# A change to a kernel

A Trainium2 kernel in raw Bass. Each change is traced through the code before it is run; then its result is given, and at the end why.

## The inputs

From the reference program:

~~~python
D_MODEL = 1024
BATCH = 1
SEQ = 512
DEPTH = 2
N_POOL_LAYERS = DEPTH // 2
N_ATTN_LAYERS = DEPTH - N_POOL_LAYERS
POOL_WINDOWS = (2, 4, 8, 16)
N_POOL_GROUPS = len(POOL_WINDOWS)
POOL_GROUP_DIM = D_MODEL // N_POOL_GROUPS
BRANCHES = ((128, 1), (512, 4), (2048, 16))
N_BRANCHES = len(BRANCHES)
HEAD_DIM = 64
N_HEADS = D_MODEL // HEAD_DIM
D_ATTN = N_HEADS * HEAD_DIM
ATTN_BLOCK = 128
D_FF = 2816
CONV_WIDTH = 3
EPS = 1e-6
ADA_SCALE = 0.5
CHUNK = 64
HEAD_DIM_2 = 128
MIX_WIDTH = D_MODEL
RET_WIDTH = MIX_WIDTH // 2
SB_WIDTH = MIX_WIDTH - RET_WIDTH
N_RET_HEADS = RET_WIDTH // HEAD_DIM_2
N_SB_HEADS = SB_WIDTH // HEAD_DIM_2
D_FF_2 = ((8 * D_MODEL // 3 + 255) // 256) * 256
SB_BLOCK = 128
ROPE_BASE = 10000.0
IN_WIDTHS = (RET_WIDTH, RET_WIDTH, RET_WIDTH, RET_WIDTH, SB_WIDTH, SB_WIDTH, SB_WIDTH)
IN_WIDTH = sum(IN_WIDTHS)
IN_SPLITS = tuple(int(c) for c in np.cumsum(IN_WIDTHS)[:-1])
_drawn_inputs = setup_inputs
def setup_inputs(seed=0):
    out = dict(first_inputs(seed))
    for name, value in second_inputs(seed + 1).items():
        if name != "x":
            out[name + "_2"] = value
    return out
def setup_inputs(seed=0):
    import zlib
    import numpy as np
    out = dict(_drawn_inputs(seed))
    spreads = {}
    factors = {'kv_norm_g': 4.282,
     'kv_ada_b': 5.988,
     'ffn_conv_b': 6.619,
     'ret_norm_g_2': 5.876,
     'sb_norm_g_2': 3.352,
     'norm2_g_2': 3.292,
     'final_g_2': 2.865}
    for name, (base, spread) in spreads.items():
        noise = np.random.default_rng([zlib.crc32(name.encode()), seed]).standard_normal(out[name].shape)
        drawn = base * np.exp(spread * noise) if base else spread * noise
        out[name] = __import__('jax').numpy.asarray(drawn.astype(out[name].dtype))
    for name, factor in factors.items():
        out[name] = (out[name] * factor).astype(out[name].dtype)
    return out
~~~

## The kernel

This version passes the check below. Parts that the changes do not touch are left out, as marked.

~~~python
import math
import numpy as np
import concourse.bass as bass
from concourse import mybir
F32 = mybir.dt.float32
F32R = mybir.dt.float32r
ALU = mybir.AluOpType
ACT = mybir.ActivationFunctionType
AX_X = mybir.AxisListType.X
D, S, F, KC, FC, HC = 1024, 512, 2816, 8, 22, 11
NEG = -1.0e30
EPS = 1e-6
SLOT = 2048
WSLOT = HC * 128
GRP = 5
PAIR_TILES = [("w_kv", 0, "k"), ("attn_w_q", 0, "q"), ("w_kv", 1, "k"), ("attn_w_q", 1, "q"), ("w_kv", 2, "k"),
              ("attn_w_q", 2, "q"), ("w_kv", 0, "v"), ("w_kv", 1, "v"), ("w_kv", 2, "v")]
HEADS = [(kind, x) for x in range(4) for kind in "sr"]
HEAD_TILES = {"r": (("k", 4), ("q", 0), ("v", 8), ("g", 12)), "s": (("k", 20), ("q", 16), ("v", 24))}
def plan():
    def ada(name, layer, first, blocks):
        return [("ada", first + i, [(name, layer, 0, KC, b, 1) for b in blocks[i:i + 2]])
                for i in range(0, len(blocks), 2)]
    def pairs(tiles):
        return [("main", None, tiles[i:i + 2]) for i in range(0, len(tiles), 2)]
    def mix(main, side, n=1):
        out, side = [], list(side)
        for m in main:
            out.append(m)
            out += side[:n]
            side = side[n:]
        return out, side
    def square(name, layer, blocks):
        return [(name, layer, 0, KC, n, 1) for n in blocks]
    def ffn(gate, up, down, layer):
        out = []
        for half in range(2):
            for j in range(half * HC, half * HC + HC):
                out.append(("main", None, [(gate[0], layer, 0, KC, gate[1] + j, 1),
                                           (up[0], layer, 0, KC, up[1] + j, 1)]))
            out += [("main", None, [(down, layer, half * HC, HC, n, 1)]) for n in range(8)]
        return out
# ... lines 43 to 71 left out
def words(tile):
    return tile[3] * tile[5] * 128
COLS = [("ada_b", 96), ("kv_ada_b", 16), ("norm1_g", 16), ("norm2_g", 16), ("pool_scale", 8),
        ("kv_norm_g", 8), ("final_g", 8), ("norm1_g_2", 16), ("norm2_g_2", 16), ("final_g_2", 8),
        ("ret_norm_g_2", 8), ("sb_norm_g_2", 8), ("ffn_conv_w", 132), ("ffn_conv_b", 44)]
COL = {}
NCOL = 0
# ... lines 79 to 81 left out
def slopes():
    def pow2(m):
        start = 2.0 ** (-(2.0 ** -(math.log2(m) - 3)))
        return [start ** (i + 1) for i in range(m)]
    s = np.asarray(pow2(32) + pow2(64)[0::2][:16], dtype=np.float32)
    return (-np.sort(-s)).reshape(3, 16)
# ... lines 88 to 114 left out
UNITS = plan()
USIZE = [sum(words(t) for t in u[2]) for u in UNITS]
UOFF = [0]
for _s in USIZE:
    UOFF.append(UOFF[-1] + 128 * _s)
TILES = [(u, j) for u, unit in enumerate(UNITS) if unit[0] == "main" for j in range(len(unit[2]))]
NTILE = len(TILES)
PLACE = [sum(1 for v in UNITS[:u] if v[0] == UNITS[u][0]) for u in range(len(UNITS))]
POOL0, FFN0, ATT0, WO0, FFN1, IN0, OUT0, FFN2, IN1, OUT1, FFN3 = (0, 17, 77, 149, 157, 217, 245, 253, 313, 341, 349)
BYDVE = 79
RES = {"pool": 0, FFN0: 8, WO0: 24, FFN1: 32, OUT0: 48, FFN2: 56, OUT1: 72, FFN3: 80}
POOLED = (3, 4, 5, 6, 7, 0, 1, 2)
GROUPS = (2, 3, 0, 1)
def mm_at(t):
    return t + 1 + (3 if t >= 7 else 0) + (3 if t >= 8 else 0)
def banks():
    every, n, of = (0, 1, 2, 3, 4, 5, 6), 0, {}
    def take(key, among=every):
        nonlocal n
        n += 1
        of[key] = among[n % len(among)]
# ... lines 136 to 141 left out
    for t in range(9, 17):
        take(t)
    take("norm1")
    for t in range(FFN0, ATT0):
        take(t)
    take("norm2")
    for t in range(ATT0, ATT0 + 3):
        take(t, (2, 3, 4))
    for t in range(ATT0 + 3, WO0):
        take(t, (0, 1))
    for t in range(WO0, WO0 + 3):
        take(t, (0, 1, 6))
    for t in range(WO0 + 3, FFN1):
        take(t, (2, 3, 4, 5, 7))
    take("norm3")
    for t in range(FFN1, IN0):
        take(t)
    for first, out, ffn, end in ((IN0, OUT0, FFN2, IN1), (IN1, OUT1, FFN3, NTILE)):
        for t in range(first, out):
            take(t, (0, 1))
        for t in range(out, out + 3):
            take(t, (0, 1, 3))
        for t in range(out + 3, ffn):
            take(t, (2, 4, 5, 6, 7))
        for t in range(ffn, end):
            take(t)
    take("last")
    return of
BANK = banks()
SL = slopes()
class Queue:
    def __init__(self, engine):
        self.engine, self.met = engine, {}
    def wait_ge(self, sem, value):
        if value > self.met.get(id(sem), 0):
            self.engine.wait_ge(sem, value)
            self.met[id(sem)] = value
class Core:
    def __init__(self, nc, stream, cd, colsd, xt, basd, attd, retd, out):
        self.nc = nc
        self.stream, self.cd, self.colsd, self.xt = stream, cd, colsd, xt
        self.basd, self.attd, self.retd, self.out = basd, attd, retd, out
        def at(name, offset, n, dt=F32):
            return nc.alloc_sbuf_tensor_at(name, [128, n], dt, offset=offset)
        self.XT = at("XT", 1152, 4096)
        self.H1H, self.H1L = at("H1H", 17536, 4096, F32R), at("H1L", 33920, 4096, F32R)
        self.RAW = [at(f"RAW{i}", 50304 + 8192 * i, SLOT) for i in range(2)]
        self.WH = [at(f"WH{i}", 66688 + 5632 * i, WSLOT, F32R) for i in range(3)]
        self.WL = [at(f"WL{i}", 83584 + 5632 * i, WSLOT, F32R) for i in range(3)]
        self.SS, self.SG = at("SS", 100480, 512), at("SG", 102528, 512)
        self.CO = at("CO", 104576, NCOL)
        self.MOD, self.AB, self.KON = at("MOD", 106176, 112), at("AB", 106624, 40), at("KON", 106784, 2)
        self.BAS, self.ONE128 = at("BAS", 106816, 576), at("ONES", 109120, 128)
        self.PS = [nc.alloc_psum_tensor(f"PS{i}", [128, 512], F32) for i in range(8)]
        self.AR = [at("AR0", 109632, SLOT), at("AR1", 117824, SLOT), at("AR2", 126016, SLOT)]
        self.COND = at("COND", 134208, 1024)
        early = {"SQ": [at(f"SQ{i}a", 138304 + 2048 * i, 512) for i in range(2)], "R": at("Ra", 142400, 512),
                 "T": [at(f"T{i}a", 144448 + 2048 * i, 512) for i in range(3)],
                 "V": [at(f"V{i}a", 150592 + 2048 * i, 512) for i in range(4)]}
        self.PH, self.PL = at("H2Ha", 158784, 4096, F32R), at("H2La", 175168, 4096, F32R)
        self.PU = [at(f"U{i}", 191552 + 2112 * i, 528) for i in range(2)]
        self.PV = [[at(f"V{j}{i}", 195776 + 4224 * i + 2112 * j, 528) for j in range(2)] for i in range(2)]
        self.AH, self.AL = at("H2Hb", 109632, 4096, F32R), at("H2Lb", 126016, 4096, F32R)
        self.ATT = at("ATT", 142400, 1152)
        self.QT = [at(f"QT{i}", 147008 + 6144 * i, 1536) for i in range(2)]
        self.KT = [at(f"KT{i}", 159296 + 6144 * i, 1536) for i in range(2)]
        self.VV = [at(f"VV{i}", 171584 + 6144 * i, 1536) for i in range(2)]
        self.OT, self.VF, self.STAT = at("OT", 183872, 4096), at("VF", 200256, 512), at("STAT", 202304, 16)
        self.AT = [at(f"T{i}b", 208512 + 2048 * i, 512) for i in range(3)]
        self.AV = [at(f"V{i}b", 214656 + 2048 * i, 512) for i in range(4)]
        self.SB = [at("SB0", 202368, 1536), at("SB1", 208512, 1536)]
        self.PT = [at("PT0", 214656, 1536), at("PT1", 220800, 1536)]
        late = {"SQ": [at(f"SQ{i}q", 109632 + 2048 * i, 512) for i in range(2)], "R": at("Rc", 113728, 512),
                "T": [at(f"T{i}c", 115776 + 2048 * i, 512) for i in range(3)],
                "V": [at(f"V{i}c", 121920 + 2048 * i, 512) for i in range(4)]}
        self.NORM = [early] * 3 + [late] * 6
        self.GH = [at("GHa", 158784, 5632, F32R), at("GHb", 130112, 5632, F32R)]
        self.GL = [at("GLa", 181312, 5632, F32R), at("GLb", 152640, 5632, F32R)]
        self.Y = [[at(f"Ya{i}", 203840 + 2048 * i, 512) for i in range(2)],
                  [at(f"Yb{i}", 175168 + 2048 * i, 512) for i in range(2)]]
        self.SI = [[at(f"SIa{i}", 207936 + 2048 * i, 512) for i in range(2)],
                   [at(f"SIb{i}", 179264 + 2048 * i, 512) for i in range(2)]]
        gh, gl = at("GHd", 113728, 5632, F32R), at("GLd", 136256, 5632, F32R)
        si = [at(f"SId{i}", 162880 + 2048 * i, 512) for i in range(2)]
        self.GH += [gh, gh]
        self.GL += [gl, gl]
        self.SI += [si, si]
        self.HH, self.HL = at("H2Hc", 113728, 4096, F32R), at("H2Lc", 130112, 4096, F32R)
        self.RT = at("RT", 146496, 3072)
        self.Q = [at(f"Q{i}", 158784 + 2048 * i, 512) for i in range(3)]
        self.K = [at(f"K{i}", 164928 + 2048 * i, 512) for i in range(3)]
        self.G = [at(f"G{i}", 171072 + 2048 * i, 512) for i in range(2)]
        self.W = [at(f"W{i}", 175168 + 2048 * i, 512) for i in range(3)]
        self.VR = at("VR", 181312, 512)
        self.TMP = {"k": at("TMP0", 183360, 512), "q": at("TMP1", 185408, 512)}
        self.AA, self.SPL = at("AA", 187456, 1280), at("SPL", 192576, 1280)
        self.SPH, self.SPO = at("SPH", 197696, 1280, F32R), at("SPO", 202816, 1280, F32R)
        self.KR = at("KR", 207936, 256, F32R)
        self.OB = [at(f"OB{i}", 208960 + 2048 * i, 512) for i in range(2)]
        self.OC = [at(f"OC{i}", 213056 + 2048 * i, 512) for i in range(2)]
        self.ONES = self.ONE128[:, :]
        self.IDENT, self.STRICT, self.MEANS = self.BAS[:, 0:128], self.BAS[:, 384:512], self.BAS[:, 512:576]
        self.ONE, self.EPSC = self.KON[:, 0:1], self.KON[:, 1:2]
        self.UNEGR, self.NONESR = self.KR[:, 0:128], self.KR[:, 128:256]
        self.COS, self.SIN = self.RT[:, 2048:2560], self.RT[:, 2560:3072]
        def sem(name):
            return nc.alloc_semaphore(name)
        self.raw, self.ara = [sem(f"raw{i}") for i in range(2)], [sem(f"ara{i}") for i in range(3)]
        self.d_c, self.d_co, self.d_bas, self.d_att, self.d_ret = (
            sem(n) for n in ("d_c", "d_co", "d_bas", "d_att", "d_ret"))
        self.d_x, self.d_out = [sem(f"d_x{i}") for i in range(2)], sem("d_out")
        self.kon, self.cond, self.ada, self.gain = sem("kon"), sem("cond"), sem("ada"), sem("gain")
        self.hi, self.lop, self.lod, self.mm = sem("hi"), sem("lop"), sem("lod"), sem("mm")
        self.sq, self.ssum, self.nmm, self.nln, self.nrs = (sem(n) for n in ("sq", "ssum", "nmm", "nln", "nrs"))
        self.sq2, self.ssum2, self.nmm2 = sem("sq2"), sem("ssum2"), sem("nmm2")
        self.nt, self.nv, self.nh, self.nld, self.nlp = (sem(n) for n in ("nt", "nv", "nh", "nld", "nlp"))
        self.res, self.xh, self.xl = sem("res"), sem("xh"), sem("xl")
        self.vstep, self.sstep, self.pstep = sem("vstep"), sem("sstep"), sem("pstep")
        self.pz, self.pu, self.p3, self.ph, self.pl, self.goh, self.gol = (
            sem(n) for n in ("pz", "pu", "p3", "ph", "pl", "goh", "gol"))
        self.ya, self.yc, self.sa, self.si, self.sp, self.gm, self.gh, self.gl = (
            sem(n) for n in ("ya", "yc", "sa", "si", "sp", "gm", "gh", "gl"))
        self.at, self.av1, self.ah1, self.ah0, self.av0, self.al0, self.al1 = (
            sem(n) for n in ("at", "av1", "ah1", "ah0", "av0", "al0", "al1"))
        self.qk, self.vf, self.vt, self.vv, self.s0, self.s1, self.b0, self.b4, self.ex, self.nd = (
            sem(n) for n in ("qk", "vf", "vt", "vv", "s0", "s1", "b0", "b4", "ex", "nd"))
        self.tr, self.pta, self.ptd, self.pv, self.ot, self.oh, self.olp, self.old = (
            sem(n) for n in ("tr", "pta", "ptd", "pv", "ot", "oh", "olp", "old"))
        self.t0, self.t1, self.t2, self.fac, self.xs = (sem(n) for n in ("t0", "t1", "t2", "fac", "xs"))
        self.kr, self.turn, self.tmp1, self.tmp2, self.rot, self.sinp, self.rq = (
            sem(n) for n in ("kr", "turn", "tmp1", "tmp2", "rot", "sinp", "rq"))
        self.sexp, self.mx, self.sqk, self.g0, self.vr, self.vrt, self.w = (sem(n) for n in ("sexp", "mx", "sqk", "g0", "vr", "vrt", "w"))
        self.zr, self.rd, self.ro, self.oo_r, self.rm, self.rc, self.rsq, self.gs = (
            sem(n) for n in ("zr", "rd", "ro", "oo_r", "rm", "rc", "rsq", "gs"))
        self.zs, self.abs, self.lnp, self.spl, self.zf, self.msk, self.sph, self.spo = (
            sem(n) for n in ("zs", "abs", "lnp", "spl", "zf", "msk", "sph", "spo"))
        self.lat, self.laf, self.wex, self.wst, self.so, self.oo_s, self.ssq = (
            sem(n) for n in ("lat", "laf", "wex", "wst", "so", "oo_s", "ssq"))
        self.fmm, self.fln, self.frs, self.fy, self.fg, self.fh, self.fl = (
            sem(n) for n in ("fmm", "fln", "frs", "fy", "fg", "fh", "fl"))
        self.gained, self.yd, self.yp = sem("gained"), sem("yd"), sem("yp")
    def xk(self, k):
        return chunk(self.XT, k)
    def cols(self, name, i, n=1):
        return self.CO[:, COL[name] + i:COL[name] + i + n]
    def mod(self, first, n=8):
        return self.MOD[:, first:first + n]
    def low(self, t):
        return (self.lop, t + 1) if t < BYDVE else (self.lod, t + 1 - BYDVE)
    def squared(self, v, k):
        if k == 0:
            return self.SS
        return self.NORM[v]["SQ"][1 if k == 7 or (v != 4 and k % 2 == 0) else 0]
def chunk(buf, k):
    return buf[:, 512 * k:512 * k + 512]
def plain(ap):
    return ap
def permuted(ap):
    return ap.rearrange("p (r j) -> p j r", r=4)
def natural(ap):
    return ap.rearrange("p (j r) -> p j r", r=4)
OFF, WID = (0, 512, 896, 1152), (512, 384, 256, 128)
SBK = ((2, 0), (3, 0), (4, 0), (3, 384))
LBK = ((5, 0), (6, 0), (7, 0), (6, 384))
def pe_program(c):
    nc, q = c.nc, Queue(c.nc.tensor)
    PS = c.PS
    free = {}
    def vacate(b):
        if b in free:
            q.wait_ge(*free[b])
    def mm(out, weights, moving, start, stop):
        return nc.tensor.matmul(out, weights, moving, start=start, stop=stop, skip_group_check=True)
    def three(b, t, o, hi, lo, first, last):
        wh, wl = c.WH[t % 3][:, o:o + 128], c.WL[t % 3][:, o:o + 128]
        mm(PS[b][:, :], wh, hi, first, False)
        mm(PS[b][:, :], wh, lo, False, False)
        return mm(PS[b][:, :], wl, hi, False, last)
    def gemm(t, H, L, ready, freed, mid=None):
        b, n = BANK[t], UNITS[TILES[t][0]][2][TILES[t][1]][3]
        q.wait_ge(*c.low(t))
        vacate(b)
        for k in range(n):
            if mid and k in (2, 4):
                mid(k)
            if ready:
                q.wait_ge(*ready(k))
            ins = three(b, t, 128 * k, chunk(H, k), chunk(L, k), k == 0, k == n - 1)
        ins.then_inc(c.mm, 1)
        free[b] = freed
# ... lines 332 to 349 left out
    def turn4(b, blocks, sem):
        for n, block in enumerate(blocks):
            ins = nc.tensor.transpose(PS[b][:, 128 * n:128 * n + 128], block, c.IDENT)
        ins.then_inc(sem, 1)
    def norm(v, b):
        q.wait_ge(c.kon, 1)
        q.wait_ge(c.ssum, 6 * v + 6)
        vacate(b)
        mm(PS[b][:, :], c.ONES, c.SS[:, :], True, False)
        q.wait_ge(c.sq, 8 * v + 8)
        mm(PS[b][:, :], c.ONES, c.squared(v, 7)[:, :], False, True).then_inc(c.nmm, 1)
        free[b] = (c.nln, v + 1)
    def normed(a):
        return lambda k: (c.nlp, 4 * a + k // 2 + 1) if k % 2 else (c.nld, 4 * a + k // 2 + 1)
    def split(first):
        return lambda k: (c.xl, first + k + 1)
# ... lines 366 to 397 left out
        def freed(j, up):
            if up:
                return (c.gm, 22 * f + j + 1)
            return (c.yc, 22 * f + j + 1) if f < 2 else (c.sa, 22 * (f - 2) + j + 1)
# ... lines 402 to 419 left out
    def turn_v(p, g):
        q.wait_ge(c.vf, 3 * p + g + 1)
        vacate(5)
        q.wait_ge(c.d_bas, 16)
        turn4(5, [c.VF[:, 128 * n:128 * n + 128] for n in range(4)], c.vt)
        free[5] = (c.vv, 3 * p + g + 1)
    def scores(p, r):
        i, u = p % 2, 4 * p + r
        QT, KT = c.QT[i], c.KT[i]
        q.wait_ge(c.qk, 6 * p + 6)
        for hh in range(2):
            po = slice(64 * hh, 64 * hh + 64)
            vacate(2 + hh)
            mm(PS[2 + hh][:, :], QT[po, 128 * r:128 * r + 128], KT[po, 0:512], True, True).then_inc(c.s0, 1)
            if hh == 0:
                vacate(4)
# ... lines 436 to 444 left out
    def turn_p(p, r, x):
        u = 4 * p + r
        b = 6 + (3 * u + x) % 2 if p < 7 else (7, 2, 3)[x]
        q.wait_ge(c.nd, 2 * u + 2)
        vacate(b)
        turn4(b, [c.SB[u % 2][:, 512 * x + 128 * n:512 * x + 128 * n + 128] for n in range(4)], c.tr)
        free[b] = (c.ptd, u + 1) if x == 1 else (c.pta, 2 * u + (x == 2) + 1)
    def values(p, r):
        u = 4 * p + r
        VV, PT = c.VV[p % 2], c.PT[u % 2]
# ... lines 455 to 473 left out
        def mid(k):
            if k == 2:
                if p and x == 0:
                    turn_v(p - 1, 2)
                if x in (7, 8):
                    turn_v(p, x - 7)
                if p and x in (0, 2, 4, 7):
                    turn_p(p - 1, {0: 0, 2: 1, 4: 2, 7: 3}[x], 2)
                if x == 7:
                    scores(p, 0)
                elif p and x in (0, 2, 5):
                    scores(p - 1, {0: 1, 2: 2, 5: 3}[x])
# ... lines 486 to 496 left out
    def tail(n):
        if n in (0, 9, 17):
            values(7, {0: 0, 9: 1, 17: 2}[n])
        elif n in (7, 15, 20):
            for third in range(3):
                turn_p(7, {7: 1, 15: 2, 20: 3}[n], third)
            if n == 20:
                values(7, 3)
        elif n in (8, 16):
            scores(7, {8: 2, 16: 3}[n])
    def ho(k):
        return (c.old if k % 2 else c.olp, k // 2 + 1)
# ... lines 509 to 513 left out
    def products(l, x, K, Q, done):
        for y in range(4):
            b, c0 = SBK[y]
            vacate(b)
            ins = mm(PS[b][:, c0:c0 + WID[y]], K[:, 128 * y:128 * y + 128], Q[:, 128 * y:512], c0 == 0, True)
        ins.then_inc(done, 1)
    def r1(l, x):
        h, n = 4 * l + x, (2 * x + 1) % 3
        q.wait_ge(c.rq, 2 * h + 2)
        products(l, x, c.K[n], c.Q[n], c.zr)
        for y in (0, 1, 2, 3):
            free[SBK[y][0]] = (c.rd, 4 * h + y + 1)
    def r2(l, x):
        h, n = 4 * l + x, 2 * x + 1
        vacate(5)
        q.wait_ge(c.w, 8 * l + n + 1)
        for y in range(4):
            q.wait_ge(c.rd, 4 * h + y + 1)
            ins = mm(PS[5][:, 128 * y:512], c.W[n % 3][:, 128 * y:128 * y + 128], c.AA[:, OFF[y]:OFF[y] + WID[y]],
                     y == 0, y == 3)
        ins.then_inc(c.ro, 1)
        free[5] = (c.oo_r, h + 1)
    def r3(l, x):
        h = 4 * l + x
        q.wait_ge(c.oo_r, h + 1)
        vacate(6)
        mm(PS[6][:, :], c.ONES, c.OB[1][:, :], True, True).then_inc(c.rm, 1)
        free[6] = (c.rc, h + 1)
    def s1(l, x):
        h, n = 4 * l + x, 2 * x % 3
        q.wait_ge(c.sqk, 2 * h + 2)
        products(l, x, c.K[n], c.Q[n], c.zs)
        for y in (0, 1, 2, 3):
            free[SBK[y][0]] = (c.zf, 4 * h + y + 1)
# ... lines 548 to 561 left out
    def s3(l, x):
        h, n = 4 * l + x, 2 * x
        vacate(2)
        q.wait_ge(c.w, 8 * l + n + 1)
        for y in range(4):
            q.wait_ge(c.wst, 4 * h + 4 - y)
            ins = mm(PS[2][:, 128 * y:512], c.W[n % 3][:, 128 * y:128 * y + 128], c.AA[:, OFF[y]:OFF[y] + WID[y]],
                     y == 0, y == 3)
        ins.then_inc(c.so, 1)
        free[2] = (c.oo_s, h + 1)
    def finish(l, x, r):
        n = 8 * l + 2 * x + r
        b = 6 if r else 7
        q.wait_ge(c.rsq if r else c.ssq, 4 * l + x + 1)
        vacate(b)
        mm(PS[b][:, :], c.ONES, c.OC[r][:, :], True, True).then_inc(c.fmm, 1)
        free[b] = (c.fln, n + 1)
    def turn_w(l, n):
        q.wait_ge(c.vr, 8 * l + n + 1)
        vacate(7)
        turn4(7, [c.VR[:, 128 * k:128 * k + 128] for k in range(4)], c.vrt)
        free[7] = (c.w, 8 * l + n + 1)
    def both():
        norm(4, 7)
        q.wait_ge(c.ssum2, 7)
        vacate(6)
        mm(PS[6][:, :], c.ONES, c.SG[:, :], True, True).then_inc(c.nmm2, 1)
        free[6] = (c.t0, 1)
    for l, first, out, f, ffn0 in ((0, IN0, OUT0, 2, FFN2), (1, IN1, OUT1, 3, FFN3)):
# ... lines 591 to 621 left out
        def mixed(k):
            return (c.fl, 8 * l + (2 * k + 2 if k < 4 else 2 * k - 7))
        def hook(n):
            if n == 3:
                finish(l, 3, 0)
                r2(l, 3)
            elif n == 9:
                r3(l, 3)
            elif n == 14:
                finish(l, 3, 1)
# ... lines 632 to 637 left out
def act_program(c):
    nc, q = c.nc, Queue(c.nc.scalar)
    PS = c.PS
    made = 0
    def table(name):
        nc.scalar.preload_act_table_set(name + "_and_others")
    def act(out, src, fn=ACT.Copy, **kw):
        return nc.scalar.activation(out, src, fn, **kw)
    def prep(t):
        nonlocal made
        while made <= min(t, NTILE - 1):
            u, j = TILES[made]
            o, n = sum(words(x) for x in UNITS[u][2][:j]), words(UNITS[u][2][j])
            q.wait_ge(c.raw[PLACE[u] % 2], 16 * (PLACE[u] // 2 + 1))
            if made >= 3:
                q.wait_ge(c.mm, mm_at(made - 3))
            act(c.WH[made % 3][:, 0:n], c.RAW[PLACE[u] % 2][:, o:o + n]).then_inc(c.hi, 1)
            made += 1
    def square(v, k, second=False):
# ... lines 657 to 671 left out
    def root(v, b, out):
        q.wait_ge(c.nmm, v + 1)
        q.wait_ge(c.kon, 1)
        act(out[:, :], PS[b][:, :], ACT.Ln, bias=c.EPSC, scale=1.0 / D).then_inc(c.nln, 1)
        q.wait_ge(c.nln, v + 1)
        act(out[:, :], out[:, :], ACT.Exp, scale=-0.5).then_inc(c.nrs, 1)
    def high(a, v, k, gains, shift):
        q.wait_ge(c.nt, 8 * a + k + 1)
        act(chunk(c.H1H, k), c.NORM[v]["T"][k % 3][:, :], ACT.Identity, scale=c.AB[:, gains + k:gains + k + 1],
            bias=c.mod(shift + k, 1)).then_inc(c.nh, 1)
    def split_x(k, gains, freed):
        q.wait_ge(c.mm, freed)
        act(chunk(c.H1H, k), c.xk(k), scale=gains[:, k:k + 1]).then_inc(c.xh, 1)
    table("silu")
    nc.scalar.dma_start(c.COND[:, :], c.cd.partition_broadcast(128)).then_inc(c.d_c, 16)
    q.wait_ge(c.d_c, 16)
    act(c.COND[:, :], c.COND[:, :], ACT.Silu).then_inc(c.cond, 1)
    table("natural_log_exp")
    for k in range(8):
# ... lines 691 to 699 left out
    def pooled(i):
        n = POOLED[i]
        b = n - 3 if i < 5 else BANK[4 + n]
        q.wait_ge(c.mm, 4 if i < 5 else mm_at(4 + n))
        q.wait_ge(c.pz, 1)
        q.wait_ge(c.p3, i - 1)
        act(c.PU[i % 2][:, 16:528], PS[b][:, :]).then_inc(c.pu, 1)
    def pooled_high(i):
        n = POOLED[i]
        q.wait_ge(c.p3, i + 1)
        act(chunk(c.PH, n), c.PV[i % 2][(n // 2 + 1) % 2][:, 16:528]).then_inc(c.ph, 1)
    pooled(0)
    pooled(1)
# ... lines 713 to 721 left out
    for d in range(2):
        prep(9 + d)
        for e, g in enumerate(GROUPS):
            n = 2 * g + d
            q.wait_ge(c.mm, mm_at(6 + d) + e + 1)
            act(chunk(c.H1H, n), PS[BANK["grp", d, g]][:, :], scale=c.cols("pool_scale", n)).then_inc(c.goh, 1)
    for n in range(8):
        prep(11 + n)
        q.wait_ge(c.res, RES["pool"] + n + 1)
        square(1, n)
    def ffn(f, t0, v=None, late=None, gains=None):
# ... lines 733 to 736 left out
        for half in range(2):
            for jj in range(HC):
# ... lines 739 to 741 left out
                SI = c.SI[f][i]
# ... lines 743 to 745 left out
                if f < 2:
                    q.wait_ge(c.mm, mm_at(ta))
                    q.wait_ge(c.gl, n - 2 if jj > 1 else 0)
                    act(c.Y[f][i][:, :], PS[BANK[ta]][:, :], ACT.Identity,
                        scale=c.cols("ffn_conv_w", f * 66 + 44 + j), bias=c.cols("ffn_conv_b", f * 22 + j)
                        ).then_inc(c.ya, 1)
                    q.wait_ge(c.yc, n)
                    act(SI[:, :], c.Y[f][i][:, :], ACT.Silu).then_inc(c.si, 1)
                else:
                    q.wait_ge(c.sa, n - 44)
                    act(SI[:, :], SI[:, :], ACT.Silu).then_inc(c.si, 1)
                prep(ta + 3)
                q.wait_ge(c.gm, n)
                if half and jj == 0:
                    q.wait_ge(c.mm, mm_at(t0 + 29))
                act(chunk(c.GH[f], jj), SI[:, :]).then_inc(c.gh, 1)
            if half:
                table("natural_log_exp")
# ... lines 764 to 787 left out
    for k in range(8):
        T = c.AT[k % 3][:, :]
        q.wait_ge(c.at, k + 1)
        act(permuted(chunk(c.AH, k)), T, ACT.Identity, scale=c.AB[:, 24 + k:25 + k], bias=c.mod(96 + k, 1)
            ).then_inc(c.ah1, 1)
        act(permuted(chunk(c.H1H, k)), T, ACT.Identity, scale=c.AB[:, 16 + k:17 + k], bias=c.mod(48 + k, 1)
            ).then_inc(c.ah0, 1)
# ... lines 795 to 800 left out
    def v_copy(p, g):
        q.wait_ge(c.vt, 3 * p + g + 1)
        q.wait_ge(c.pv, 4 * p - 4)
        act(chunk(c.VV[p % 2], g), PS[5][:, :]).then_inc(c.vv, 1)
    def exps(p, r):
        u = 4 * p + r
        for hh in range(2):
            z, o = 8 * (u % 2) + 4 * hh, 768 * hh
            sb = c.SB[u % 2][:, o:o + 768]
            q.wait_ge(c.mx, 2 * u + hh + 1)
            act(sb, sb, ACT.Exp, bias=c.STAT[:, z + 1:z + 2], scale=1.0, accum_out=c.STAT[:, z + 2:z + 3]
                ).then_inc(c.ex, 1)
    def p_copy(p, r, x):
        u = 4 * p + r
        b = 6 + (3 * u + x) % 2 if p < 7 else (7, 2, 3)[x]
        q.wait_ge(c.tr, 3 * u + x + 1)
        q.wait_ge(c.pv, u - 1)
        act(chunk(c.PT[u % 2], x), PS[b][:, :]).then_inc(c.pta, 1)
    def o_copy(p, r):
        q.wait_ge(c.pv, 4 * p + r + 1)
        act(c.OT[:, 512 * p + 128 * r:512 * p + 128 * r + 128], PS[5][:, 0:128]).then_inc(c.ot, 1)
    def out_high(k):
        q.wait_ge(c.ot, 4 * k + 4)
        q.wait_ge(c.mm, mm_at(ATT0 + 68))
        act(natural(chunk(c.H1H, k)), chunk(c.OT, k).rearrange("p (r j) -> p j r", r=4)).then_inc(c.oh, 1)
    for t in range(72):
        p, x = divmod(t, 9)
# ... lines 828 to 844 left out
        if what == "v":
            q.wait_ge(c.vt, 3 * p + g)
            act(c.VF[:, :], PS[BANK[ATT0 + t]][:, :]).then_inc(c.vf, 1)
        else:
            q.wait_ge(c.pv, 4 * p - 4)
# ... lines 850 to 884 left out
    def s1(h):
        q.wait_ge(c.zs, h + 1)
        q.wait_ge(c.ro, h)
        for y in range(4):
            b, c0 = SBK[y]
            act(c.AA[:, OFF[y]:OFF[y] + WID[y]], PS[b][:, c0:c0 + WID[y]], ACT.Abs).then_inc(c.abs, 1)
        for y in range(4):
            a = c.AA[:, OFF[y]:OFF[y] + WID[y]]
# ... lines 893 to 897 left out
        for y in range(4):
            q.wait_ge(c.msk, 4 * h + y + 1)
            act(c.SPH[:, OFF[y]:OFF[y] + WID[y]], c.SPL[:, OFF[y]:OFF[y] + WID[y]]).then_inc(c.sph, 1)
    def s2(h):
        for y in (3, 2, 1, 0):
            a = c.AA[:, OFF[y]:OFF[y] + WID[y]]
            q.wait_ge(c.laf, 4 * h + 4 - y)
            act(a, a, ACT.Exp).then_inc(c.wex, 1)
    def s3(h):
        q.wait_ge(c.so, h + 1)
        q.wait_ge(c.fl, 2 * h - 1)
        act(c.OB[0][:, :], PS[2][:, :]).then_inc(c.oo_s, 1)
        q.wait_ge(c.oo_s, h + 1)
        act(c.OC[0][:, :], c.OB[0][:, :], ACT.Square).then_inc(c.ssq, 1)
    def r2(h):
        q.wait_ge(c.ro, h + 1)
        q.wait_ge(c.fl, 2 * h)
        act(c.OB[1][:, :], PS[5][:, :]).then_inc(c.oo_r, 1)
    def r3(h):
        q.wait_ge(c.rc, h + 1)
        act(c.OC[1][:, :], c.OB[1][:, :], ACT.Square).then_inc(c.rsq, 1)
    def gate(h):
        table("silu")
        g = c.G[h % 2]
        q.wait_ge(c.g0, h + 1)
        act(g[:, :], g[:, :], ACT.Silu).then_inc(c.gs, 1)
        table("natural_log_exp")
    def finish(h, r):
        n = 2 * h + r
        OB, OC = c.OB[r], c.OC[r]
        q.wait_ge(c.fmm, n + 1)
        act(OC[:, :], PS[6 if r else 7][:, :], ACT.Ln, bias=c.EPSC, scale=1.0 / 128).then_inc(c.fln, 1)
        q.wait_ge(c.fln, n + 1)
        act(OC[:, :], OC[:, :], ACT.Exp, scale=-0.5).then_inc(c.frs, 1)
        q.wait_ge(c.fg if r else c.fy, h + 1 if r else n + 1)
        act(chunk(c.HH, h % 4 if r else 4 + h % 4), OB[:, :]).then_inc(c.fh, 1)
    def w_copy(l, n):
        q.wait_ge(c.vrt, 8 * l + n + 1)
        if n >= 3:
            q.wait_ge(c.so if n % 2 else c.ro, 4 * l + (n - 3) // 2 + 1)
        act(c.W[n % 3][:, :], PS[7][:, :]).then_inc(c.w, 1)
    def both():
        root(4, 7, c.SS)
        T = c.NORM[4]["SQ"][0][:, :]
        q.wait_ge(c.t1, 1)
        act(T, T, ACT.Ln, bias=c.EPSC, scale=1.0 / D).then_inc(c.sstep, 1)
        q.wait_ge(c.sstep, 1)
        act(T, T, ACT.Exp, scale=-0.5).then_inc(c.t2, 1)
    for l, first, out, f, ffn0 in ((0, IN0, OUT0, 2, FFN2), (1, IN1, OUT1, 3, FFN3)):
        prep(first + 2)
        q.wait_ge(c.mm, mm_at(first - 1))
        act(c.KR[:, :], c.BAS[:, 128:384]).then_inc(c.kr, 1)
        for t in range(28):
            x, ph = divmod(t, 7)
# ... lines 952 to 962 left out
            if t == 0:
                if l == 0:
                    both()
                else:
                    q.wait_ge(c.gl, 66)
                    q.wait_ge(c.sp, 22)
                    root(6, 7, c.SG)
# ... lines 970 to 1000 left out
        prep(ffn0 + 2)
        def late():
            q.wait_ge(c.g0, 4 * l + 4)
            root(5 + 2 * l, 7, c.SG)
            table("silu")
        ffn(f, ffn0, 6 + 2 * l, late, None if l else c.cols("norm1_g_2", 8, 8))
    q.wait_ge(c.gl, 88)
    q.wait_ge(c.sp, 44)
    root(8, BANK["last"], c.SG)
def dve_program(c):
    nc, q = c.nc, Queue(c.nc.vector)
    PS = c.PS
    made, unit, adas, steps = 0, 0, 0, 0
    def tt(out, a, b, op):
        return nc.vector.tensor_tensor(out, a, b, op)
    def stt(out, a, s, b, op0, op1):
        return nc.vector.scalar_tensor_tensor(out, a, s, b, op0, op1)
    def step(ins):
        nonlocal steps
        steps += 1
        ins.then_inc(c.vstep, 1)
        q.wait_ge(c.vstep, steps)
    def modulation(u):
        nonlocal adas
        AR, first = c.AR[adas % 3], UNITS[u][1]
# ... lines 1026 to 1049 left out
    def gains(n, first, name, i, scale, count=8):
        q.wait_ge(c.ada, adas)
        q.wait_ge(c.d_co, 16)
        stt(c.AB[:, first:first + count], c.mod(scale, count), 1.0, c.cols(name, i, count), ALU.add, ALU.mult
            ).then_inc(c.gain, 1)
        q.wait_ge(c.gain, n)
    def add_square(v, k):
        if k in (0, 7):
            return
        q.wait_ge(c.sq, 8 * v + k + 1)
        q.wait_ge(c.ssum, 6 * v + k - 1)
        tt(c.SS[:, :], c.SS[:, :], c.squared(v, k)[:, :], ALU.add).then_inc(c.ssum, 1)
    def scale(a, v, k, gains, shift):
        T, V = c.NORM[v]["T"][k % 3], c.NORM[v]["V"][k % 4]
        q.wait_ge(c.nrs, v + 1)
        q.wait_ge(c.nh, 8 * a + k - 2 if k >= 3 else 8 * a)
        tt(T[:, :], c.xk(k), c.NORM[v]["R"][:, :], ALU.mult).then_inc(c.nt, 1)
        q.wait_ge(c.nt, 8 * a + k + 1)
        q.wait_ge(c.nlp, 4 * a + (k - 4) // 2 + 1 if k >= 4 and k % 2 else 4 * a)
        q.wait_ge(c.nld, 4 * a + (k - 4) // 2 + 1 if k >= 4 and k % 2 == 0 else 4 * a)
        nc.vector.tensor_scalar(V[:, :], T[:, :], c.AB[:, gains + k:gains + k + 1], c.mod(shift + k, 1), ALU.mult,
                                ALU.add).then_inc(c.nv, 1)
    def low(a, v, k):
        if k % 2 == 0:
            q.wait_ge(c.nv, 8 * a + k + 1)
            q.wait_ge(c.nh, 8 * a + k + 1)
            tt(chunk(c.H1L, k), c.NORM[v]["V"][k % 4][:, :], chunk(c.H1H, k).bitcast(F32), ALU.subtract
               ).then_inc(c.nld, 1)
    def residual(first, n, t, gate=None):
        b = BANK[t]
        q.wait_ge(c.mm, mm_at(t))
        if gate is None:
            tt(c.xk(n), PS[b][:, :], c.xk(n), ALU.add).then_inc(c.res, 1)
        else:
            stt(c.xk(n), PS[b][:, :], c.mod(gate + n, 1), c.xk(n), ALU.mult, ALU.add).then_inc(c.res, 1)
        q.wait_ge(c.res, first + n + 1)
    def split_x(first, k, gains):
        q.wait_ge(c.xh, first + k + 1)
        stt(chunk(c.H1L, k), c.xk(k), gains[:, k:k + 1], chunk(c.H1H, k).bitcast(F32), ALU.mult, ALU.subtract
            ).then_inc(c.xl, 1)
# ... lines 1090 to 1106 left out
        u, V = c.PU[i % 2], c.PV[i % 2]
# ... lines 1108 to 1138 left out
    def ffn(f, t0, v=None, gate=None, gains=None):
# ... lines 1140 to 1143 left out
        for half in range(2):
            for jj in range(HC):
# ... lines 1146 to 1148 left out
                SI = c.SI[f][i]
                prep(ta + 2)
                if f < 2:
                    Y, P = c.Y[f][i], PS[BANK[ta]]
# ... lines 1153 to 1156 left out
                else:
                    q.wait_ge(c.mm, mm_at(ta))
                    q.wait_ge(c.nrs, 6 if f == 2 else 8)
                    tt(SI[:, :], PS[BANK[ta]][:, :], c.SG[:, :], ALU.mult).then_inc(c.sa, 1)
                prep(ta + 3)
                q.wait_ge(c.mm, mm_at(ta + 1))
                if f < 2:
                    q.wait_ge(c.si, n)
                else:
                    q.wait_ge(c.sp, n - 44)
                tt(SI[:, :], SI[:, :], PS[BANK[ta + 1]][:, :], ALU.mult).then_inc(c.gm, 1)
                q.wait_ge(c.gh, n)
                tt(chunk(c.GL[f], jj), SI[:, :], chunk(c.GH[f], jj).bitcast(F32), ALU.subtract).then_inc(c.gl, 1)
            for n in range(8):
                t = t0 + 30 * half + 22 + n
# ... lines 1172 to 1176 left out
                if f == 1 and n:
                    q.wait_ge(c.sq2, n + 1)
                    q.wait_ge(c.ssum2, n - 1)
                    tt(c.SG[:, :], c.SG[:, :], c.NORM[v]["SQ"][0 if n == 7 else 1][:, :], ALU.add).then_inc(c.ssum2, 1)
                if gains is not None:
                    split_x(16 * f - 16, n, gains)
# ... lines 1183 to 1194 left out
    def scale_kv(k):
        T = c.AT[k % 3]
        q.wait_ge(c.nrs, 3)
        q.wait_ge(c.mm, mm_at(ATT0 - 1))
        q.wait_ge(c.av0, k - 2)
        tt(T[:, :], c.xk(k), c.SG[:, :], ALU.mult).then_inc(c.at, 1)
        q.wait_ge(c.at, k + 1)
        q.wait_ge(c.al1, k - 1)
        nc.vector.tensor_scalar(c.AV[(2 * k + 1) % 4][:, :], T[:, :], c.AB[:, 24 + k:25 + k], c.mod(96 + k, 1),
                                ALU.mult, ALU.add).then_inc(c.av1, 1)
# ... lines 1205 to 1240 left out
    def weights(p, r):
        u = 4 * p + r
        for hh in range(2):
            z, o = 8 * (u % 2) + 4 * hh, 768 * hh
            sb = c.SB[u % 2][:, o:o + 768]
            q.wait_ge(c.ex, 2 * u + hh + 1)
            step(nc.vector.reciprocal(c.STAT[:, z + 3:z + 4], c.STAT[:, z + 2:z + 3]))
            nc.vector.tensor_scalar(sb, sb, c.STAT[:, z + 3:z + 4], None, ALU.mult).then_inc(c.nd, 1)
    def p_copy(p, r):
        u = 4 * p + r
        b = 6 + (3 * u + 1) % 2 if p < 7 else 2
        q.wait_ge(c.tr, 3 * u + 2)
        q.wait_ge(c.pv, u - 1)
        nc.vector.tensor_copy(chunk(c.PT[u % 2], 1), PS[b][:, :]).then_inc(c.ptd, 1)
    def out_low(k):
        q.wait_ge(c.oh, k + 1)
        tt(natural(chunk(c.H1L, k)), chunk(c.OT, k).rearrange("p (r j) -> p j r", r=4),
           natural(chunk(c.H1H, k).bitcast(F32)), ALU.subtract).then_inc(c.old, 1)
    for t in range(72):
        p, x = divmod(t, 9)
# ... lines 1261 to 1292 left out
    for k in range(8):
        if k < 7:
            scale(2, 3, k + 1, 32, 72)
        low(2, 3, k)
    tt(c.AB[:, 0:8], c.cols("final_g", 0, 8), c.cols("norm1_g_2", 0, 8), ALU.mult).then_inc(c.gain, 1)
    q.wait_ge(c.gain, 9)
    ffn(1, FFN1, 4, 88, c.AB[:, 0:8])
    prep(IN0 + 2)
    def both():
        T = c.NORM[4]["SQ"][0][:, :]
        q.wait_ge(c.nrs, 5)
        q.wait_ge(c.nmm2, 1)
        tt(T, c.SS[:, :], PS[6][:, :], ALU.mult).then_inc(c.t0, 1)
        q.wait_ge(c.t0, 1)
        tt(T, T, c.SS[:, :], ALU.mult).then_inc(c.t1, 1)
        q.wait_ge(c.t2, 1)
        tt(c.SG[:, :], T, c.SS[:, :], ALU.mult).then_inc(c.fac, 1)
    def s1(h):
        q.wait_ge(c.abs, 4 * h + 4)
# ... lines 1312 to 1321 left out
        for y in range(4):
            o = slice(OFF[y], OFF[y] + WID[y])
            q.wait_ge(c.sph, 4 * h + y + 1)
            tt(c.SPO[:, o], c.SPL[:, o], c.SPH[:, o].bitcast(F32), ALU.subtract).then_inc(c.spo, 1)
    def s2(h):
        for y in (3, 2, 1, 0):
            b, c0 = LBK[y]
            a = c.AA[:, OFF[y]:OFF[y] + WID[y]]
            q.wait_ge(c.lat, 4 * h + (3 if y == 3 else 4 - y))
            tt(a, a, PS[b][:, c0:c0 + WID[y]], ALU.add).then_inc(c.laf, 1)
            q.wait_ge(c.wex, 4 * h + 4 - y)
            tt(a[:, 0:128], a[:, 0:128], c.STRICT, ALU.mult).then_inc(c.wst, 1)
    def r1(h):
        q.wait_ge(c.zr, h + 1)
        q.wait_ge(c.d_ret, 16 * (h // 4 + 1))
        q.wait_ge(c.so, h + 1)
        for y in range(4):
            b, c0 = SBK[y]
            tt(c.AA[:, OFF[y]:OFF[y] + WID[y]], PS[b][:, c0:c0 + WID[y]],
               c.RT[:, 512 * (h % 4):512 * (h % 4) + WID[y]], ALU.mult).then_inc(c.rd, 1)
    def r3(h):
        q.wait_ge(c.rm, h + 1)
        stt(c.OB[1][:, :], PS[6][:, :], -1.0 / 128, c.OB[1][:, :], ALU.mult, ALU.add).then_inc(c.rc, 1)
    def finish(h, r):
        n = 2 * h + r
        OB, out = c.OB[r][:, :], h % 4 if r else 4 + h % 4
        q.wait_ge(c.frs, n + 1)
        stt(OB, OB, c.cols("ret_norm_g_2" if r else "sb_norm_g_2", h), c.OC[r][:, :], ALU.mult, ALU.mult
            ).then_inc(c.fy, 1)
        if r:
            q.wait_ge(c.fy, n + 1)
            q.wait_ge(c.gs, h + 1)
            tt(OB, OB, c.G[h % 2][:, :], ALU.mult).then_inc(c.fg, 1)
        q.wait_ge(c.fh, n + 1)
        tt(chunk(c.HL, out), OB, chunk(c.HH, out).bitcast(F32), ALU.subtract).then_inc(c.fl, 1)
    for l, first, out, f, ffn0 in ((0, IN0, OUT0, 2, FFN2), (1, IN1, OUT1, 3, FFN3)):
        for t in range(28):
# ... lines 1359 to 1375 left out
            P = PS[BANK[first + t]][:, :]
# ... lines 1377 to 1385 left out
            elif ph in (2, 5):
                q.wait_ge(c.vrt, 8 * l + n)
                tt(c.VR[:, :], P, c.SG[:, :], ALU.mult).then_inc(c.vr, 1)
            elif ph in (3, 4):
                q.wait_ge(c.tmp2, 2 * h + ph - 2)
                q.wait_ge(c.turn, l + 1)
                tt((c.K if ph == 3 else c.Q)[n % 3][:, :], P, c.COS, ALU.mult).then_inc(c.rot, 1)
            else:
                tt(c.G[h % 2][:, :], P, c.SG[:, :], ALU.mult).then_inc(c.g0, 1)
            if t == 0:
                q.wait_ge(c.d_ret, 16 * (l + 1))
                tt(c.COS, c.COS, c.SG[:, :], ALU.mult)
                tt(c.SIN, c.SIN, c.SG[:, :], ALU.mult).then_inc(c.turn, 1)
            if l == 0 and 1 <= t <= 8:
                stt(c.xk(t - 1), c.xk(t - 1), c.cols("final_g", t - 1), c.SS[:, :], ALU.mult, ALU.mult
# ... lines 1401 to 1417 left out
    for k in (0, 1, 3, 4, 6, 7):
        stt(c.xk(k), c.xk(k), c.cols("final_g_2", k), c.SG[:, :], ALU.mult, ALU.mult).then_inc(c.yd, 1)
def pool_program(c):
    nc, q = c.nc, Queue(c.nc.gpsimd)
    made = 0
    def tt(out, a, b, op):
        return nc.gpsimd.tensor_tensor(out, a, b, op)
    def prep(t):
        nonlocal made
        while made <= min(t, BYDVE - 1):
            u, j = TILES[made]
            o, n, i = sum(words(x) for x in UNITS[u][2][:j]), words(UNITS[u][2][j]), made % 3
            q.wait_ge(c.hi, made + 1)
            tt(c.WL[i][:, 0:n], c.RAW[PLACE[u] % 2][:, o:o + n], c.WH[i][:, 0:n].bitcast(F32), ALU.subtract
               ).then_inc(c.lop, 1)
            made += 1
    def low(a, v, k):
        q.wait_ge(c.nv, 8 * a + k + 1)
        q.wait_ge(c.nh, 8 * a + k + 1)
        tt(chunk(c.H1L, k), c.NORM[v]["V"][k % 4][:, :], chunk(c.H1H, k).bitcast(F32), ALU.subtract
           ).then_inc(c.nlp, 1)
# ... lines 1439 to 1445 left out
    def pooled_low(i):
        n = POOLED[i]
        q.wait_ge(c.ph, i + 1)
        tt(chunk(c.PL, n), c.PV[i % 2][(n // 2 + 1) % 2][:, 16:528], chunk(c.PH, n).bitcast(F32), ALU.subtract
           ).then_inc(c.pl, 1)
# ... lines 1451 to 1466 left out
    for k in (0, 2, 4, 6):
        q.wait_ge(c.oh, k + 1)
        tt(natural(chunk(c.H1L, k)), chunk(c.OT, k).rearrange("p (r j) -> p j r", r=4),
           natural(chunk(c.H1H, k).bitcast(F32)), ALU.subtract).then_inc(c.olp, 1)
    for k in (1, 3, 5, 7):
        low(2, 3, k)
    for l in range(2):
# ... lines 1474 to 1483 left out
        for n in range(22):
            SI = c.SI[2][n % HC % 2][:, :]
            q.wait_ge(c.si, 44 + 22 * l + n + 1)
            tt(SI, SI, c.SG[:, :], ALU.mult).then_inc(c.sp, 1)
    for n, k in enumerate((2, 5)):
# ... lines 1489 to 1493 left out
    def load(u):
        n, dst = PLACE[u], None
        if UNITS[u][0] == "ada":
            dst, sem = c.AR[n % 3], c.ara[n % 3]
            q.wait_ge(c.ada, n - 2)
        else:
            dst, sem = c.RAW[n % 2], c.raw[n % 2]
            if n >= 2:
                before = [t for t, (v, _) in enumerate(TILES) if PLACE[v] == n - 2][-1]
                q.wait_ge(*c.low(before))
        src = c.stream[UOFF[u]:UOFF[u + 1]].rearrange("(p n) -> p n", p=128)
        nc.sync.dma_start(dst[:, 0:USIZE[u]], src).then_inc(sem, 16)
# ... lines 1506 to 1512 left out
    after = {TILES[t][0]: t for t in (ATT0 + 5, IN0 + 5, IN1 + 5)}
# ... lines 1514 to 1530 left out
def program(nc, *arrays):
    c = Core(nc, *arrays)
    with nc.Block():
        sp_program(c)
        pe_program(c)
        act_program(c)
        dve_program(c)
        pool_program(c)
# ... lines 1539 to 1556 left out
def kernel(**inputs):
# ... lines 1558 to 1564 left out
    args = [nc.dram_tensor(n, a.shape, F32, kind="ExternalInput").ap() for n, a in arrays.items()]
    y = nc.dram_tensor("y", (D, S), F32, kind="ExternalOutput").ap()
# ... lines 1567 to 1570 left out
~~~

## The check

Each version is built for the chip and then run in the instruction-level simulator with its race detector on. The run must end, and the outputs must be finite and agree with the reference within bounds. A version can fail by a data race, a semaphore race, a deadlock, NaN or inf, wrong values, a read of memory that it has not written, or a refusal by the build. The simulator fills memory that was never written with NaN and refuses most reads of bytes that still belong to an earlier tile.

## Change 1, to the kernel above

~~~diff
--- before.py
+++ after.py
@@ -184,61 +184,61 @@
         def at(name, offset, n, dt=F32):
             return nc.alloc_sbuf_tensor_at(name, [128, n], dt, offset=offset)
         self.XT = at("XT", 1152, 4096)
-        self.H1H, self.H1L = at("H1H", 17536, 4096, F32R), at("H1L", 33920, 4096, F32R)
-        self.RAW = [at(f"RAW{i}", 50304 + 8192 * i, SLOT) for i in range(2)]
-        self.WH = [at(f"WH{i}", 66688 + 5632 * i, WSLOT, F32R) for i in range(3)]
-        self.WL = [at(f"WL{i}", 83584 + 5632 * i, WSLOT, F32R) for i in range(3)]
-        self.SS, self.SG = at("SS", 100480, 512), at("SG", 102528, 512)
-        self.CO = at("CO", 104576, NCOL)
-        self.MOD, self.AB, self.KON = at("MOD", 106176, 112), at("AB", 106624, 40), at("KON", 106784, 2)
-        self.BAS, self.ONE128 = at("BAS", 106816, 576), at("ONES", 109120, 128)
+        self.MOD, self.AB, self.KON = at("MOD", 17536, 112), at("AB", 17984, 40), at("KON", 18144, 2)
+        self.H1H, self.H1L = at("H1H", 18432, 4096, F32R), at("H1L", 35072, 4096, F32R)
+        self.RAW = [at(f"RAW{i}", 51456 + 8192 * i, SLOT) for i in range(2)]
+        self.WH = [at(f"WH{i}", 68096 + 5632 * i, WSLOT, F32R) for i in range(3)]
+        self.WL = [at(f"WL{i}", 84992 + 5632 * i, WSLOT, F32R) for i in range(3)]
+        self.SS, self.SG = at("SS", 101888, 512), at("SG", 103936, 512)
+        self.CO = at("CO", 105984, NCOL)
+        self.BAS, self.ONE128 = at("BAS", 107584, 576), at("ONES", 109888, 128)
         self.PS = [nc.alloc_psum_tensor(f"PS{i}", [128, 512], F32) for i in range(8)]
-        self.AR = [at("AR0", 109632, SLOT), at("AR1", 117824, SLOT), at("AR2", 126016, SLOT)]
-        self.COND = at("COND", 134208, 1024)
-        early = {"SQ": [at(f"SQ{i}a", 138304 + 2048 * i, 512) for i in range(2)], "R": at("Ra", 142400, 512),
-                 "T": [at(f"T{i}a", 144448 + 2048 * i, 512) for i in range(3)],
-                 "V": [at(f"V{i}a", 150592 + 2048 * i, 512) for i in range(4)]}
-        self.PH, self.PL = at("H2Ha", 158784, 4096, F32R), at("H2La", 175168, 4096, F32R)
-        self.PU = [at(f"U{i}", 191552 + 2112 * i, 528) for i in range(2)]
-        self.PV = [[at(f"V{j}{i}", 195776 + 4224 * i + 2112 * j, 528) for j in range(2)] for i in range(2)]
-        self.AH, self.AL = at("H2Hb", 109632, 4096, F32R), at("H2Lb", 126016, 4096, F32R)
-        self.ATT = at("ATT", 142400, 1152)
-        self.QT = [at(f"QT{i}", 147008 + 6144 * i, 1536) for i in range(2)]
-        self.KT = [at(f"KT{i}", 159296 + 6144 * i, 1536) for i in range(2)]
-        self.VV = [at(f"VV{i}", 171584 + 6144 * i, 1536) for i in range(2)]
-        self.OT, self.VF, self.STAT = at("OT", 183872, 4096), at("VF", 200256, 512), at("STAT", 202304, 16)
-        self.AT = [at(f"T{i}b", 208512 + 2048 * i, 512) for i in range(3)]
-        self.AV = [at(f"V{i}b", 214656 + 2048 * i, 512) for i in range(4)]
-        self.SB = [at("SB0", 202368, 1536), at("SB1", 208512, 1536)]
-        self.PT = [at("PT0", 214656, 1536), at("PT1", 220800, 1536)]
-        late = {"SQ": [at(f"SQ{i}q", 109632 + 2048 * i, 512) for i in range(2)], "R": at("Rc", 113728, 512),
-                "T": [at(f"T{i}c", 115776 + 2048 * i, 512) for i in range(3)],
-                "V": [at(f"V{i}c", 121920 + 2048 * i, 512) for i in range(4)]}
+        self.AR = [at(f"AR{i}", 110400 + 8192 * i, SLOT) for i in range(3)]
+        self.COND = at("COND", 134976, 1024)
+        early = {"SQ": [at(f"SQ{i}a", 139072 + 2048 * i, 512) for i in range(2)], "R": at("Ra", 143168, 512),
+                 "T": [at(f"T{i}a", 145216 + 2048 * i, 512) for i in range(3)],
+                 "V": [at(f"V{i}a", 151360 + 2048 * i, 512) for i in range(4)]}
+        self.PH, self.PL = at("H2Ha", 159584, 4096, F32R), at("H2La", 175968, 4096, F32R)
+        self.PU = [at(f"U{i}", 192384 + 2112 * i, 528) for i in range(2)]
+        self.PV = [[at(f"V{j}{i}", 196608 + 4224 * i + 2112 * j, 528) for j in range(2)] for i in range(2)]
+        self.AH, self.AL = at("H2Hb", 110592, 4096, F32R), at("H2Lb", 127488, 4096, F32R)
+        self.ATT = at("ATT", 143872, 1152)
+        self.QT = [at(f"QT{i}", 148480 + 6144 * i, 1536) for i in range(2)]
+        self.KT = [at(f"KT{i}", 160768 + 6144 * i, 1536) for i in range(2)]
+        self.VV = [at(f"VV{i}", 173056 + 6144 * i, 1536) for i in range(2)]
+        self.OT, self.VF, self.STAT = at("OT", 185344, 4096), at("VF", 201728, 512), at("STAT", 203776, 16)
+        self.AT = [at(f"T{i}b", 209984 + 2048 * i, 512) for i in range(3)]
+        self.AV = [at(f"V{i}b", 216128 + 2048 * i, 512) for i in range(4)]
+        self.SB = [at("SB0", 203840, 1536), at("SB1", 209984, 1536)]
+        self.PT = [at("PT0", 216128, 1536), at("PT1", 222272, 1536)]
+        late = {"SQ": [at(f"SQ{i}q", 110592 + 2048 * i, 512) for i in range(2)], "R": at("Rc", 114688, 512),
+                "T": [at(f"T{i}c", 116736 + 2048 * i, 512) for i in range(3)],
+                "V": [at(f"V{i}c", 122880 + 2048 * i, 512) for i in range(4)]}
         self.NORM = [early] * 3 + [late] * 6
-        self.GH = [at("GHa", 158784, 5632, F32R), at("GHb", 130112, 5632, F32R)]
-        self.GL = [at("GLa", 181312, 5632, F32R), at("GLb", 152640, 5632, F32R)]
-        self.Y = [[at(f"Ya{i}", 203840 + 2048 * i, 512) for i in range(2)],
-                  [at(f"Yb{i}", 175168 + 2048 * i, 512) for i in range(2)]]
-        self.SI = [[at(f"SIa{i}", 207936 + 2048 * i, 512) for i in range(2)],
-                   [at(f"SIb{i}", 179264 + 2048 * i, 512) for i in range(2)]]
-        gh, gl = at("GHd", 113728, 5632, F32R), at("GLd", 136256, 5632, F32R)
-        si = [at(f"SId{i}", 162880 + 2048 * i, 512) for i in range(2)]
+        self.GH = [at("GHa", 160768, 5632, F32R), at("GHb", 131328, 5632, F32R)]
+        self.GL = [at("GLa", 183808, 5632, F32R), at("GLb", 153984, 5632, F32R)]
+        self.Y = [[at(f"Ya{i}", 206336 + 2048 * i, 512) for i in range(2)],
+                  [at(f"Yb{i}", 176512 + 2048 * i, 512) for i in range(2)]]
+        self.SI = [[at(f"SIa{i}", 210432 + 2048 * i, 512) for i in range(2)],
+                   [at(f"SIb{i}", 180608 + 2048 * i, 512) for i in range(2)]]
+        gh, gl = at("GHd", 114720, 5632, F32R), at("GLd", 139264, 5632, F32R)
+        si = [at(f"SId{i}", 161792 + 2048 * i, 512) for i in range(2)]
         self.GH += [gh, gh]
         self.GL += [gl, gl]
         self.SI += [si, si]
-        self.HH, self.HL = at("H2Hc", 113728, 4096, F32R), at("H2Lc", 130112, 4096, F32R)
-        self.RT = at("RT", 146496, 3072)
-        self.Q = [at(f"Q{i}", 158784 + 2048 * i, 512) for i in range(3)]
-        self.K = [at(f"K{i}", 164928 + 2048 * i, 512) for i in range(3)]
-        self.G = [at(f"G{i}", 171072 + 2048 * i, 512) for i in range(2)]
-        self.W = [at(f"W{i}", 175168 + 2048 * i, 512) for i in range(3)]
-        self.VR = at("VR", 181312, 512)
-        self.TMP = {"k": at("TMP0", 183360, 512), "q": at("TMP1", 185408, 512)}
-        self.AA, self.SPL = at("AA", 187456, 1280), at("SPL", 192576, 1280)
-        self.SPH, self.SPO = at("SPH", 197696, 1280, F32R), at("SPO", 202816, 1280, F32R)
-        self.KR = at("KR", 207936, 256, F32R)
-        self.OB = [at(f"OB{i}", 208960 + 2048 * i, 512) for i in range(2)]
-        self.OC = [at(f"OC{i}", 213056 + 2048 * i, 512) for i in range(2)]
+        self.HH, self.HL = at("H2Hc", 115456, 4096, F32R), at("H2Lc", 132096, 4096, F32R)
+        self.RT = at("RT", 148480, 3072)
+        self.Q = [at(f"Q{i}", 160768 + 2048 * i, 512) for i in range(3)]
+        self.K = [at(f"K{i}", 166912 + 2048 * i, 512) for i in range(3)]
+        self.G = [at(f"G{i}", 173056 + 2048 * i, 512) for i in range(2)]
+        self.W = [at(f"W{i}", 177152 + 2048 * i, 512) for i in range(3)]
+        self.VR = at("VR", 183296, 512)
+        self.TMP = {"k": at("TMP0", 185344, 512), "q": at("TMP1", 187392, 512)}
+        self.AA, self.SPL = at("AA", 189440, 1280), at("SPL", 194560, 1280)
+        self.SPH, self.SPO = at("SPH", 199680, 1280, F32R), at("SPO", 204800, 1280, F32R)
+        self.KR = at("KR", 209920, 256, F32R)
+        self.OB = [at(f"OB{i}", 210944 + 2048 * i, 512) for i in range(2)]
+        self.OC = [at(f"OC{i}", 215040 + 2048 * i, 512) for i in range(2)]
         self.ONES = self.ONE128[:, :]
         self.IDENT, self.STRICT, self.MEANS = self.BAS[:, 0:128], self.BAS[:, 384:512], self.BAS[:, 512:576]
         self.ONE, self.EPSC = self.KON[:, 0:1], self.KON[:, 1:2]
~~~

### Trace

1. The diff has one region, the constructor of `Core`.
 - MOD, AB and KON move to 17536, just after XT.
 - H1H, H1L, RAW, WH, WL, SS, SG, CO, BAS and ONES shift up.
 - AR, COND, the early norm buffers, PH, PL, PU and PV shift up.
 - Attention (AH to PT), the late norm set, GHa/GLa/Ya/SIa and GHb/GLb/Yb/SIb shift, with small gaps.
 - GHd goes to 114720, GLd to 139264, and SId goes down to 161792.
 - HH, HL, RT, Q, K, G, W, VR, TMP, AA, SPL, SPH, SPO, KR, OB and OC shift.
 - Shapes, dtypes, PSUM, semaphores and engine programs are untouched.

2. Permanent buffers, in bytes. XT is 1152 to 17536. MOD ends at 17984, AB at 18144, KON at 18152. H1H is 18432 to 34816, H1L 35072 to 51456, RAW to 67840. WH is 68096 to 84992, WL to 101888, SS to 103936, SG to 105984. The COLS widths sum to 400, so CO is 1600 bytes and ends at 107584. BAS takes 2304 to 109888, and ONES 512 to 110400. Nothing overlaps, and every phase buffer starts at 110400 or above.

3. Top of memory. PT1 is 222272 + 6144 = 228416. The 224 KiB partition is 229376, leaving 960 bytes. PT1 formerly ended at 226944, already above the 208 KiB left by a full scratch carveout, so this kernel does not keep that carveout at the top. The printed numbers fit. Whether a smaller reserve sits at the very top is not printed.

4. Pool phase. AR is 110400 to 134976, COND to 139072, SQ to 143168, R to 145216, T to 151360, V to 159552. PH is 159584 to 175968, PL to 192352, PU 192384 to 196608, PV to 205056. All are disjoint. FFN0's GHa (160768 to 183296) and GLa (183808 to 206336) lie over PH, PL, PU and PV. Their writes follow FFN0 matmuls. PE takes matmuls in order, and the pool matmuls consumed the ph and pl products. V early ends below GHa, so scaling for norm 1 stays clear of FFN0's gates.

5. Attention entry. AH is 110592 to 126976 and AL 127488 to 143872. Two contacts are new. AH chunk 7 (124928 to 126976) reaches 192 bytes into AR2, which starts at 126784. AL chunk 7 (141824 to 143872) reaches 704 bytes into Ra. Could AR2 still be read by a modulation? Modulation runs on DVE, and blocks 96 + 16 in pairs make 56 units, so AR2's last unit is 53, ahead of 54 and 55 in AR0 and AR1, which AH chunks 0 to 7 covered already. The ACT write waits `q.wait_ge(c.at, k + 1)`, a DVE increment after `q.wait_ge(c.mm, mm_at(ATT0 - 1))`. Modulation's body is partly left out, but the unit order makes AR2 the older tenant. Ra serves `scale` for v = 0 and 1; `scale_kv` reads SG. Those reads precede FFN0's matmuls, which `scale_kv` awaits.

6. ATT is now 143872 to 148480: Ra's tail, T0 (145216 to 147264) and part of T1 (147264 to 149312). Formerly 142400 to 147008 touched Ra, T0 and part of T1. Its DMA wait is left out, yet it must guard the same three tenants, so no new reader appears.

7. Attention interior. QT is 148480 to 160768, KT to 173056, VV to 185344, OT to 201728, VF to 203776, STAT to 203840, SB0 to 209984, SB1 to 216128, PT0 to 222272. AT coincides with SB1, and AV lies on PT0 and the first 2048 bytes of PT1, as formerly. One new contact: AT0 (209984 to 212032) over Ya1 (208384 to 210432), 448 bytes. Is Ya1 finished? FFN0's last Y read feeds SI, then GH and GL, then the down tiles, and `mm_at(ATT0 - 1)` is the last of those. That wait stands before the AT0 write.

8. Late norm. SQ is 110592 to 114688, R to 116736, T to 122880, V to 131072. These sit on AH and the start of AL, whose matmul reads end before WO. GHb starts at 131328, above V, so norm 3's scaling does not touch FFN1. GHb ends at 153856, GLb is 153984 to 176512, Yb to 180608, SIb to 184704, below OT at 185344. Their old tenants AL, ATT, QT, KT and VV are read before the FFN1 matmuls that gate these writes.

9. Retention buffers. HH is 115456 to 131840, HL 132096 to 148480, RT to 160768, Q to 166912, K to 173056, G to 177152, W to 183296, VR to 185344, TMP to 189440, AA to 194560, SPL to 199680, SPH to 204800, SPO to 209920, KR to 210944, OB to 215040, OC to 219136. All are disjoint, and the late SQ used by `both` ends below HH. HH chunk 7 now meets GHb chunk 0, and G1 (175104 to 177152) meets Yb0. Both are written after IN0 tiles, hence after FFN1's down tiles on PE. RT now reaches GLb chunk 3; the RT load's wait is left out, but it already had to cover GHb chunks 8 to 10, which the final down tile reads, and that tile also ends every GLb read.

10. FFN2 and FFN3. GHd is 114720 to 137248, 32 bytes above late SQ. It covers late R, but norms 5 to 8 root into SG, and `scale` last uses R for v = 3. GLd is 139264 to 161792 and SId 161792 to 165888. Now GLd chunk 10 (159744 to 161792) covers half of Q0 (160768 to 162816). SId0 covers the rest of Q0 and half of Q1, and SId1 covers Q1's other half and part of Q2. Formerly SId covered Q2 and K0.

11. Is Q1 live when SId0 is first written? Q1's last tenant is n = 7, read in `r1(l, 3)` on PE. DVE writes SI after `q.wait_ge(c.mm, mm_at(ta))` with ta = FFN2's first tile. The Trainium skill's page "TensorE: Matmul & The Clock Gate" states that matmuls start and complete in program order, so r1's products are complete. Q0 (n = 6) and Q2 (n = 5) are older. GL chunk 10 is later still.

12. The reverse direction, layer 1. Q0 is refilled from PSUM of tile IN1 + 1, Q1 from tile IN1 + 4. Both follow FFN2's down tiles, which read GLd and needed gl up to 66. DVE's gl reads SI and also waits gh, and its gm waited sp, so ACT, DVE and Pool are all done with SId. ACT additionally holds `q.wait_ge(c.gl, 66)` and `q.wait_ge(c.sp, 22)`. The left-out lines writing the s-head K and Q still need that PSUM tile. FFN3 repeats the pattern, with no layer behind it.

13. Legality. All offsets are multiples of 32, above the 4-byte element rule. Tensors keep their start partition, and each name has its former writer. No never-written byte becomes read, since each view moves whole.

14. Forecast. Every new contact joins tenants separated by a TensorE completion or by a wait on a later increment of the old tenant's queue. The riskiest is SId and GLd over Q0 to Q2, closed by `q.wait_ge(c.mm, mm_at(ta))`. Remaining doubt lies in unseen DMA waits and the 960 bytes at the top. The version is expected to pass.

Verdict before the run: it passes the check (chance of passing: 92 in 100).

### Result

The version passed the check. It also gave the right result on a Trainium2 chip.

## Why change 1 passed

A near version was refused by the build:

~~~text
AssertionError: SBUF tensor H2La_83 offset=175984 not aligned to 32
  line 1567, in kernel: program(nc, *args, y)
  line 1532, in program: c = Core(nc, *arrays)
  line 201, in __init__: self.PH, self.PL = at("H2Ha", 159584, 4096, F32R), at("H2La", 175984, 4096, F32R)
  line 185, in at: return nc.alloc_sbuf_tensor_at(name, [128, n], dt, offset=offset)
~~~

From that version to this one:

~~~diff
--- before.py
+++ after.py
@@ -199,5 +199,5 @@
                  "T": [at(f"T{i}a", 145216 + 2048 * i, 512) for i in range(3)],
                  "V": [at(f"V{i}a", 151360 + 2048 * i, 512) for i in range(4)]}
-        self.PH, self.PL = at("H2Ha", 159584, 4096, F32R), at("H2La", 175984, 4096, F32R)
+        self.PH, self.PL = at("H2Ha", 159584, 4096, F32R), at("H2La", 175968, 4096, F32R)
         self.PU = [at(f"U{i}", 192384 + 2112 * i, 528) for i in range(2)]
         self.PV = [[at(f"V{j}{i}", 196608 + 4224 * i + 2112 * j, 528) for j in range(2)] for i in range(2)]
~~~

The change only moves SBUF views, so it holds if every view is aligned, fits, and shares bytes only with finished tenants.

The near version shows the first condition. Its `at("H2La", 175984, ...)` met the message `offset=175984 not aligned to 32`: 175984 = 32 × 5499 + 16. The passing line has 175968 = 32 × 5499, exactly where PH ends (159584 + 16384). The near placement would have ended at 192368, below PU at 192384, so alignment and not overlap stopped it. The 32-byte rule comes from the message. The build stopped there, so that run says nothing about later lines or races.

The likeliest place for a race is Q0 to Q2. GLd now ends at 161792, inside Q0, and SId0 and SId1 cover 161792 to 165888, the rest of Q0, all of Q1 and half of Q2. Before FFN2 writes SI, DVE executes `q.wait_ge(c.mm, mm_at(ta))`. The Trainium skill's TensorE page says matmuls complete in program order, so the products of both head kinds that read Q are done by then. PT1 ends highest, at 228416 of 229376 bytes.

The trace in hindsight. The forecast was right. Step 13 decided the alignment question: "All offsets are multiples of 32" holds on recount, 175968 included, though the step tied it to the 4-byte element rule and not to a builder rule. Steps 10 to 12 decided the sharing question.

Step 7 is false in "One new contact". AT2 (214080 to 216128) now also meets SIa1 (212480 to 214528) by 448 bytes; formerly SIa ended at 212032 and AT2 began at 212608. AT1 (212032 to 214080) likewise now meets SIa0 (210432 to 212480) by 448 bytes; formerly SIa0 ended at 209984 and AT1 began at 210560. The same wait on `mm_at(ATT0 - 1)` closes both.

Steps 5, 6 and 9 rested partly on left-out plan, modulation and load lines. The pass settles the doubts about those waits and about the top 960 bytes for the simulator; the chip result was also right.

To carry over. When hand-placed SBUF views are moved, check each offset against the builder's 32-byte alignment, then list every new pair of views that share bytes and find the wait between the old reader and the new writer.
